# A change to a kernel

A Trainium2 kernel in Tile for eight cores. Each change is traced through the code before it is run; then its result is given, and at the end why.

## The inputs

From the reference program:

~~~python
D_MODEL = 1024
BATCH = 1
SEQ = 256
DEPTH = 1
RMS_EPS = 1e-6
NEG_INF = -1e30
SSD_EXPAND = 2
SSD_D_INNER = SSD_EXPAND * D_MODEL
SSD_HEAD_DIM = 64
SSD_N_HEADS = SSD_D_INNER // SSD_HEAD_DIM
SSD_N_GROUPS = 8
SSD_D_STATE = 128
SSD_CONV = 4
SSD_CHUNK = 128
SSD_GN = SSD_N_GROUPS * SSD_D_STATE
SSD_CONV_DIM = SSD_D_INNER + 2 * SSD_GN
ATT_HEAD_DIM = 64
ATT_N_HEADS = 16
ATT_WIDTH = ATT_N_HEADS * ATT_HEAD_DIM
MOBA_BLOCK = 256
MOBA_TOPK = 3
ATT_Q_BLOCK = 128
ROPE_THETA = 500000.0
ROT_DIM = ATT_HEAD_DIM // 4
FFN_HIDDEN = 2816
FFN_CONV = 3
IN_SIZES = (SSD_D_INNER, SSD_CONV_DIM, SSD_N_HEADS, ATT_WIDTH, ATT_WIDTH, ATT_WIDTH, 2 * D_MODEL)
IN_DIM = int(sum(IN_SIZES))
IN_OFFSETS = tuple(int(v) for v in np.cumsum(IN_SIZES)[:-1])
kernel_name = "hybrid_ssd_moba_convffn_block"
_drawn_inputs = setup_float32
def setup_float32(seed: int = 0) -> dict:
    key = jax.random.key(0)
    ks = jax.random.split(key, 20)
    f32 = jnp.float32
    def nrm(k, shape, scale):
        return jax.random.normal(k, shape, f32) * scale
    L = DEPTH
    dt0 = jnp.exp(jax.random.uniform(ks[5], (L, SSD_N_HEADS), f32, np.log(1e-3), np.log(1e-1)))
    return {
        "x": nrm(ks[0], (BATCH, SEQ, D_MODEL), 1.0),
        "norm1_w": 1.0 + nrm(ks[1], (L, D_MODEL), 0.02),
        "w_in": nrm(ks[2], (L, D_MODEL, IN_DIM), D_MODEL ** -0.5),
        "b_gate": nrm(ks[3], (L, 2 * D_MODEL), 0.01),
        "ssd_conv_w": nrm(ks[4], (L, SSD_CONV, SSD_CONV_DIM), SSD_CONV ** -0.5),
        "ssd_conv_b": nrm(ks[6], (L, SSD_CONV_DIM), 0.01),
        "ssd_dt_bias": dt0 + jnp.log(-jnp.expm1(-dt0)),
        "ssd_a_log": jnp.log(jax.random.uniform(ks[7], (L, SSD_N_HEADS), f32, 1.0, 16.0)),
        "ssd_d": 1.0 + nrm(ks[8], (L, SSD_N_HEADS), 0.01),
        "ssd_norm_w": 1.0 + nrm(ks[9], (L, SSD_D_INNER), 0.02),
        "w_ssd_proj": nrm(ks[10], (L, SSD_D_INNER, D_MODEL), SSD_D_INNER ** -0.5),
        "w_att_proj": nrm(ks[11], (L, ATT_WIDTH, D_MODEL), ATT_WIDTH ** -0.5),
        "w_out": nrm(ks[12], (L, D_MODEL, D_MODEL), D_MODEL ** -0.5),
        "norm2_w": 1.0 + nrm(ks[13], (L, D_MODEL), 0.02),
        "w_ffn_up": nrm(ks[14], (L, D_MODEL, 2 * FFN_HIDDEN), D_MODEL ** -0.5),
        "ffn_conv_w": nrm(ks[15], (L, FFN_CONV, FFN_HIDDEN), FFN_CONV ** -0.5),
        "ffn_conv_b": nrm(ks[16], (L, FFN_HIDDEN), 0.01),
        "w_ffn_down": nrm(ks[17], (L, FFN_HIDDEN, D_MODEL), FFN_HIDDEN ** -0.5),
        "norm_f_w": 1.0 + nrm(ks[18], (D_MODEL,), 0.02),
    }
def setup_float32(seed=0):
    import zlib
    import numpy as np
    out = dict(_drawn_inputs(seed))
    spreads = {}
    factors = {'norm1_w': 3.098,
     'b_gate': 8.0,
     'ssd_conv_b': 7.258,
     'ssd_d': 64.0,
     'ssd_norm_w': 5.329,
     'norm2_w': 3.991,
     'ffn_conv_b': 24.192,
     'norm_f_w': 8.43}
    for name, (base, spread) in spreads.items():
        noise = np.random.default_rng([zlib.crc32(name.encode()), seed]).standard_normal(out[name].shape)
        drawn = base * np.exp(spread * noise) if base else spread * noise
        out[name] = __import__('jax').numpy.asarray(drawn.astype(out[name].dtype))
    for name, factor in factors.items():
        out[name] = (out[name] * factor).astype(out[name].dtype)
    return out
def setup_inputs():
    return {k: jnp.asarray(v).astype(jnp.bfloat16) for k, v in setup_float32(0).items()}
~~~

## The kernel

This version passes the check below.

~~~python
from contextlib import ExitStack
import numpy as np
import ml_dtypes
from concourse import mybir, bass
SH8 = ("core_a", "core_b", "hbm")
G = [list(range(8))]
A = mybir.AluOpType
F = mybir.ActivationFunctionType
BF = mybir.dt.bfloat16
F32 = mybir.dt.float32
EPS = 1e-6
def input_shard_spec():
    return {
        "ssd_norm_w": (None, SH8),
        "ssd_a_log": (None, SH8),
        "ssd_d": (None, SH8),
        "ssd_dt_bias": (None, SH8),
        "w_ssd_proj": (None, None, SH8),
        "w_att_proj": (None, None, SH8),
        "w_out": (None, None, SH8),
        "ffn_conv_w": (None, None, SH8),
        "ffn_conv_b": (None, SH8),
        "w_ffn_down": (None, SH8, None),
    }
def _consts():
    i = np.arange(128)
    ident = (i[:, None] == i[None, :]).astype(np.float32)
    tri = (i[:, None] <= i[None, :]).astype(np.float32)
    strict = (i[:, None] > i[None, :]).astype(np.float32)
    ones = np.ones((128, 128), np.float32)
    neg = np.where(i[None, :] > i[:, None], -1e30, 0.0).astype(np.float32)
    perm = np.zeros((128, 128), np.float32)
    for h in range(2):
        for d in range(8):
            perm[h * 64 + d + 8, h * 64 + d] = -1.0
            perm[h * 64 + d, h * 64 + d + 8] = 1.0
    blk = (i[:64, None] // 4 == i[None, :64] // 4).astype(np.float32)
    fold = (3 + 4 * (i[:, None] % 16) == np.arange(67)[None, :]).astype(np.float32)
    inv = np.float32(500000.0) ** (-np.arange(0, 16, 2, dtype=np.float32) / np.float32(16))
    ang = np.arange(256, dtype=np.float32)[None, :] * inv[:, None]
    cos = np.ones((128, 256), np.float32)
    sin = np.zeros((128, 256), np.float32)
    for h in range(2):
        for half in range(2):
            cos[h * 64 + half * 8:h * 64 + half * 8 + 8] = np.cos(ang)
            sin[h * 64 + half * 8:h * 64 + half * 8 + 8] = np.sin(ang)
    rest = np.concatenate([tri, ones, tri, strict, neg, perm, cos, sin], axis=1)
    j = np.arange(64)
    res = [((i[:, None] % 16 == j[None, :] // 4) & (i[:, None] // 16 == 2 * (j[None, :] % 4) + o)).astype(np.float32) for o in range(2)]
    fold = np.concatenate([fold] + res, axis=1)
    return ident.astype(ml_dtypes.bfloat16), rest.astype(ml_dtypes.bfloat16), blk, fold.astype(ml_dtypes.bfloat16)
def kernel(tc, ins, outs):
    nc = tc.nc
    V, S, PL, PE, SP = nc.vector, nc.scalar, nc.gpsimd, nc.tensor, nc.sync
    c_id, c_rest, c_blk, c_fold = _consts()
    d_id = nc.inline_tensor(c_id, name="c_id")
    d_rest = nc.inline_tensor(c_rest, name="c_rest")
    d_blk = nc.inline_tensor(c_blk, name="c_blk")
    d_fold = nc.inline_tensor(c_fold, name="c_fold")
    with tc.sbuf_pool(name="sb", bufs=1) as sb, tc.psum_pool(name="ps", bufs=4) as pp:
        def T(shape, dtype, name):
            return sb.tile(shape, dtype, name=name)
        def bank(shape, dtype, name):
            nb[0] += 1
            tag = "b0" if nb[0] % 2 or nb[1] else "b1"
            return pp.tile(shape, dtype, name=name, tag=tag)
        nb = [0, 0]
        mm = PE.matmul
        att_all = [T([128, 8, 128], BF, f"att_all{t}") for t in range(2)]
        ssd_all = [T([128, 8, 256], BF, f"ssd_all{t}") for t in range(2)]
        mrg_all = [T([128, 8, 128], BF, f"mrg_all{t}") for t in range(2)]
        x1_all = T([128, 8, 256], BF, "x1_all")
        ss_all = T([128, 8, 2], F32, "ss_all")
        red = [T([128, 1024], BF, f"red{t}") for t in range(2)]
        res = T([128, 2, 128], BF, "res")
        fin = [T([64, 8, 256], BF, f"fin{t}") for t in range(2)]
        with tc.collective(
            replica_groups=G,
            shared_outs=[att_all[0][:], att_all[1][:], ssd_all[0][:], ssd_all[1][:], mrg_all[0][:], mrg_all[1][:], x1_all[:], ss_all[:], red[0][:], red[1][:], res[:], fin[0][:], fin[1][:]],
            sems=17,
        ) as cc, ExitStack() as es:
            def gather(dst, src, i, pat="R (q k) f -> S (R q) k f"):
                inc = cc.remote_dma_broadcast_einops(dst, src, remote_sem=cc.sems[i], repeat=pat, sizes={"k": 8} if "k" in pat else None)
                cc.wait_inc(cc.sems[i], inc, acquire=[dst])
            def row_diag(r, name):
                dg = T([128, 2, 2, 128], BF, "dg_" + name)
                rh = T([128, 2], BF, "rh_" + name)
                rl = T([128, 2], F32, "rl_" + name)
                V.tensor_copy(rh[:], r[:])
                for t in range(2):
                    V.tensor_scalar(dg[:, 0, t, :], ident[:], r[:, t:t + 1], None, A.mult)
                V.tensor_tensor(rl[:], r[:], rh[:], A.subtract)
                for t in range(2):
                    V.tensor_scalar(dg[:, 1, t, :], ident[:], rl[:, t:t + 1], None, A.mult)
                return dg
            def row_bcast(dg, name):
                ps = bank([128, 256], F32, "rs_" + name)
                for i in range(2):
                    mm(ps[:], lhsT=ones_b[:], rhs=dg[:, i, :, :], start=(i == 0), stop=(i == 1))
                return ps
            def warm(n):
                wb = bank([128, 512], F32, "warm")
                for _ in range(n):
                    mm(wb[:], lhsT=wsrc[:, 0:128], rhs=wsrc[:], start=True, stop=True)
                return wb
            def bc2(ap, n=2):
                return ap.unsqueeze(1).to_broadcast([ap.shape[0], n, ap.shape[1]])
            es.enter_context(tc.manual_schedule())
            x = T([128, 2, 1024], BF, "x")
            xin = ins["x"][0]
            ident = T([128, 128], BF, "ident")
            vec1 = T([8, 128], BF, "vec1")
            dtb = T([128, 4], BF, "dtb")
            alog = T([128, 4], BF, "alog")
            dcol = T([128, 2], BF, "dcol")
            rest = T([128, 768], BF, "rest")
            rope = T([128, 2, 256], BF, "rope")
            w_in = ins["w_in"][0]
            cw = ins["ssd_conv_w"][0]
            cb = ins["ssd_conv_b"]
            up = ins["w_ffn_up"][0]
            dn = ins["w_ffn_down"][0]
            nf = ins["norm_f_w"][:].rearrange("(c f) -> c f", c=4)
            es.enter_context(nc.allow_non_contiguous_dma(reason="small"))
            SP.dma_start(out=ident[:], in_=d_id[:, :])
            S.dma_start(out=x[:, 0, :], in_=xin[0:128, :])
            SP.dma_start(out=x[:, 1, :], in_=xin[128:256, :])
            wsrc = T([128, 512], BF, "wsrc")
            V.memset(wsrc[:], 0.0)
            lvec = T([6, 384], BF, "lvec")
            V.memset(lvec[:], 0.0)
            dum = T([128, 1], F32, "dum")
            V.memset(dum[:], 0.0)
            pid_v = V.partition_id()
            dumo = T([128, 1], F32, "dumo")
            S.activation(dumo[:], dum[:], F.Softplus)
            S.dma_start(out=vec1[:], in_=ins["norm1_w"][0].rearrange("(r c) -> r c", c=128))
            cvec = T([5, 4096], BF, "cvec")
            PL.dma_start(out=cvec[0:4, :], in_=cw)
            PL.dma_start(out=cvec[4:5, :], in_=cb[:, :])
            S.dma_start(out=dtb[:], in_=ins["ssd_dt_bias"][:, :].to_broadcast([128, 4]))
            PL.dma_start(out=alog[:], in_=ins["ssd_a_log"][:, :].to_broadcast([128, 4]))
            sdt = ins["ssd_d"].tensor if hasattr(ins["ssd_d"], "tensor") else ins["ssd_d"]
            pid = SP.partition_id()
            def wload(name, off, n):
                t = T([128, 8, n], BF, "w_" + name)
                SP.dma_start(out=t[:], in_=w_in[:, bass.ds(pid * n + off, n)].rearrange("(k p) c -> p k c", p=128))
                return t
            w_xs = T([128, 8, 256], BF, "w_xs")
            for k in range(0, 8, 4):
                SP.dma_start(out=w_xs[:, k:k + 4, :], in_=w_in[k * 128:k * 128 + 512, bass.ds(pid * 256 + 2048, 256)].rearrange("(k p) c -> p k c", p=128))
            w_dt = wload("dt", 6144, 4)
            w_z = wload("z", 0, 256)
            w_B = wload("B", 4096, 128)
            w_C = wload("C", 5120, 128)
            SP.dma_start(out=rest[:], in_=d_rest[:, 0:768])
            w_q = wload("q", 6176, 128)
            w_k = wload("k", 7200, 128)
            SP.dma_start(out=rope[:], in_=d_rest[:, 768:1280].rearrange("p (a b) -> p a b", a=2))
            w_v = wload("v", 8224, 128)
            SP.dma_start(out=lvec[0:3, 0:352], in_=ins["ffn_conv_w"][0])
            SP.dma_start(out=lvec[3:4, 0:352], in_=ins["ffn_conv_b"][:, :])
            SP.dma_start(out=lvec[4:5, 0:256].rearrange("k (a c) -> k a c", a=2),
                         in_=ins["b_gate"][:, :].rearrange("k (a c) -> k a c", a=2)[:, :, bass.ds(pid * 128, 128)])
            SP.dma_start(out=lvec[4:5, 256:384], in_=ins["norm2_w"][:, bass.ds(pid * 128, 128)])
            SP.dma_start(out=lvec[5:6, 0:256], in_=ins["ssd_norm_w"][:, :])
            w_gs = wload("gs", 9248, 128)
            w_ga = wload("ga", 10272, 128)
            w_ssd = T([128, 2, 8, 128], BF, "w_ssd")
            ssw = ins["w_ssd_proj"]
            for i in range(2):
                SP.dma_start(out=w_ssd[:, i, :, :].rearrange("p k c -> p (k c)"),
                             in_=bass.AP(tensor=ssw.tensor if hasattr(ssw, "tensor") else ssw, offset=i * 16384, ap=[[32768, 8], [1024, 16], [1, 1024]]))
            w_att = T([128, 8, 128], BF, "w_att")
            SP.dma_start(out=w_att[:], in_=ins["w_att_proj"][0].rearrange("(p k) c -> p k c", k=8))
            w_oc = T([128, 8, 128], BF, "w_oc")
            x_sl = T([128, 2, 128], BF, "x_sl")
            w_ua = T([128, 8, 352], BF, "w_ua")
            w_ug = T([128, 8, 352], BF, "w_ug")
            w_dn = T([128, 3, 1024], BF, "w_dn")
            fold = T([128, 195], BF, "fold")
            blk = T([64, 64], F32, "blk")
            nfw = T([64, 256], BF, "nfw")
            SP.dma_start(out=x_sl[:], in_=xin[:, bass.ds(pid * 128, 128)].rearrange("(t p) c -> p t c", p=128))
            def load_ua(k, n):
                SP.dma_start(out=w_ua[:, k:k + n, :], in_=up[k * 128:(k + n) * 128, bass.ds(pid * 352, 352)].rearrange("(k p) c -> p k c", p=128))
            def load_ug(k, n):
                SP.dma_start(out=w_ug[:, k:k + n, :], in_=up[k * 128:(k + n) * 128, bass.ds(pid * 352 + 2816, 352)].rearrange("(k p) c -> p k c", p=128))
            load_ua(0, 4)
            SP.dma_start(out=w_oc[:], in_=ins["w_out"][0].rearrange("(p k) c -> p k c", k=8))
            def touch(eng, w, k, src):
                (eng.copy if eng is S else eng.tensor_copy)(w[0:1, k, 0:2], src)
            def late_loads0():
                touch(V, w_ua, 4, ya[0:1, 254:256])
                load_ua(4, 2)
            def late_loads1(t):
                if t == 0:
                    touch(V, w_ua, 6, mg[0:1, 0:2])
                    load_ua(6, 2)
                else:
                    touch(V, w_ug, 0, mg[0:1, 254:256])
                    load_ug(0, 1)
            def late_loads3():
                touch(V, w_ug, 1, x1w[0:1, 0:2])
                load_ug(1, 2)
            def late_loads2():
                S.copy(w_ug[0:1, 3, 0:2], x1b[0:1, 254:256])
                load_ug(3, 3)
                load_ug(6, 2)
                SP.dma_start(out=w_dn[:, 0:2, :], in_=dn[0:256, :].rearrange("(k p) c -> p k c", p=128))
                SP.dma_start(out=w_dn[0:96, 2, :], in_=dn[256:352, :])
                SP.dma_start(out=blk[:], in_=d_blk[:, :])
                SP.dma_start(out=fold[:], in_=d_fold[:, :])
                SP.dma_start(out=nfw[:], in_=bass.AP(tensor=nf.tensor, offset=nf.offset, ap=[[0, 16], [256, 4], [1, 256]]))
            tri_ones = rest[:, 0:256]
            tri = rest[:, 0:128]
            ones = rest[:, 128:256]
            cbmask = rest[:, 0:384]
            strict = rest[:, 384:512]
            neg = rest[:, 512:640]
            perm = rest[:, 640:768]
            cos = rope[:, 0, :]
            sin = rope[:, 1, :]
            one_t = T([128, 1], F32, "one_t")
            V.memset(one_t[:], 1.0)
            epst = T([128, 1], F32, "epst")
            V.memset(epst[:], EPS)
            mhalf = T([128, 2], F32, "mhalf")
            V.memset(mhalf[:], -0.5)
            e_t = T([128, 4], F32, "e_t")
            V.memset(e_t[:], float(np.e))
            ones_b = T([128, 128], BF, "ones_b")
            V.memset(ones_b[:], 1.0)
            cin = T([128, 4, 260], BF, "cin")
            V.memset(cin[:, :, 0:4], 0.0)
            abuf = T([128, 3, 258], BF, "abuf")
            V.memset(abuf[:, :, 0:2], 0.0)
            warm(6)
            ss1 = T([128, 2], F32, "ss1")
            sh1 = T([128, 2, 2], F32, "sh1")
            junk0 = T([128, 1024], BF, "junk0")
            junk1 = T([128, 1024], BF, "junk1")
            xT = T([128, 8, 256], BF, "xT")
            tps = [bank([128, 2, 256], BF, "tp") for g in range(4)]
            vp = bank([128, 8], BF, "vp")
            for t in range(2):
                if t == 1:
                    PE.transpose(vp[:], vec1[:], ident[0:8, 0:8])
                for k in range(8):
                    PE.transpose(tps[k // 2][:, k % 2, t * 128:t * 128 + 128], x[:, t, k * 128:k * 128 + 128], ident[:])
            for t in range(2):
                V.scalar_tensor_tensor(junk1[:, 0:512], x[:, t, 0:512], 1.0, x[:, t, 0:512], A.mult, A.mult, accum_out=sh1[:, 0, t:t + 1])
                S.activation(junk0[:, 0:512], x[:, t, 512:1024], F.Square, accum_out=sh1[:, 1, t:t + 1])
            n1w = T([128, 8], F32, "n1w")
            V.tensor_copy(n1w[:], vp[:])
            cvs = T([5, 512], BF, "cvs")
            ms1 = T([128, 2], F32, "ms1")
            for kk in (2, 6):
                V.tensor_tensor(xT[:, kk:kk + 2, :], tps[kk // 2][:], n1w[:, kk:kk + 2].unsqueeze(2).to_broadcast([128, 2, 256]), A.mult)
            for kk in (0, 1, 4, 5):
                S.activation(xT[:, kk, :], tps[kk // 2][:, kk % 2, :], F.Copy, scale=n1w[:, kk:kk + 1])
            V.tensor_copy(cvs[:, 0:256], cvec[:, bass.ds(pid_v * 256, 256)])
            V.tensor_copy(cvs[:, 256:512].rearrange("k (a c) -> k a c", a=2),
                          cvec[:, 2048:4096].rearrange("k (a c) -> k a c", a=2)[:, :, bass.ds(pid_v * 128, 128)])
            PL.tensor_tensor(ss1[:], sh1[:, 0, :], sh1[:, 1, :], A.add)
            PL.tensor_scalar(ms1[:], ss1[:], 1.0 / 1024, EPS, A.mult, A.add)
            r1 = T([128, 2], F32, "r1")
            PL.tensor_tensor(r1[:], ms1[:], mhalf[:], A.pow)
            for t in range(2):
                PL.dma_start(out=dcol[:, t:t + 1], in_=bass.AP(tensor=sdt, offset=2 * t, ap=[[1, 2], [0, 64], [1, 1]]))
            dg1 = row_diag(r1, "n1")
            ea = T([128, 4], F32, "ea")
            PL.tensor_tensor(ea[:], e_t[:], alog[:], A.pow)
            KORD = (0, 2, 3, 1, 4, 6, 7, 5)
            def proj(dst, w, c0, n=128, part=(0, 8)):
                for i, k in list(enumerate(KORD))[part[0]:part[1]]:
                    mm(dst, lhsT=w[:, k, c0:c0 + n], rhs=xT[:, k, :], start=(i == 0), stop=(i == 7))
            def proj_tok(dst, w, ts=(0, 1)):
                for t in ts:
                    for k in range(8):
                        mm(dst[:, t, :], lhsT=xT[:, k, t * 128:t * 128 + 128], rhs=w[:, k, :], start=(k == 0), stop=(k == 7))
            pj0 = [bank([128, 256], F32, f"pj0{i}") for i in range(2)]
            for i, k in enumerate(KORD):
                for c in range(2):
                    mm(pj0[c][:], lhsT=w_xs[:, k, c * 128:c * 128 + 128], rhs=xT[:, k, :], start=(i == 0), stop=(i == 7))
            vcp = bank([128, 4, 6], BF, "vcp")
            for j in range(4):
                PE.transpose(vcp[:, j, 0:5], cvs[:, j * 128:j * 128 + 128], ident[0:5, 0:5])
            dp = bank([128, 2, 4], F32, "dp")
            proj_tok(dp, w_dt)
            vc = T([128, 4, 6], F32, "vc")
            V.tensor_copy(vc[:, :, 0:5], vcp[:, :, 0:5])
            rbp = row_bcast(dg1, "n1")
            zps = [bank([128, 256], F32, f"zp{i}") for i in range(2)]
            for i in range(2):
                proj(zps[i][:], w_z, i * 128)
            pB = bank([128, 256], F32, "pB")
            proj(pB[:], w_B, 0)
            rb = T([128, 256], F32, "rb")
            V.tensor_copy(rb[:], rbp[:])
            xb = T([128, 2, 4], F32, "xb")
            for t in range(2):
                V.scalar_tensor_tensor(xb[:, t, :], dp[:, t, :], r1[:, t:t + 1], dtb[:], A.mult, A.add)
            diag = T([128, 16, 128], BF, "diag")
            dt = T([128, 2, 4], F32, "dt")
            for tap in range(4):
                S.activation(diag[:, tap, :], ident[:], F.Copy, scale=vc[:, 0, tap:tap + 1])
                PL.tensor_tensor(diag[:, 8 + tap, :], ident[:], vc[:, 2, tap:tap + 1].to_broadcast([128, 128]), A.mult)
            S.activation(dt[:], xb[:], F.Softplus)
            S.activation(dumo[:], dum[:], F.Silu)
            V.tensor_tensor(cin[:, 0, 4:260], pj0[0][:], rb[:], A.mult)
            V.tensor_tensor(cin[:, 1, 4:260], pj0[1][:], rb[:], A.mult)
            for tap in range(4):
                V.tensor_scalar(diag[:, 4 + tap, :], ident[:], vc[:, 1, tap:tap + 1], None, A.mult)
            zz = T([128, 2, 256], BF, "zz")
            zs = T([128, 2, 256], BF, "zs")
            for i in range(2):
                V.tensor_tensor(zz[:, i, :], zps[i][:], rb[:], A.mult)
                S.activation(zs[:, i, :], zz[:, i, :], F.Silu)
            dA = T([128, 2, 4], F32, "dA")
            V.scalar_tensor_tensor(dA[:], dt[:], -1.0, ea[:].unsqueeze(1).to_broadcast([128, 2, 4]), A.mult, A.mult)
            cact = T([128, 4, 256], BF, "cact")
            def conv(j):
                cv = bank([128, 256], F32, "cv")
                for tap in range(4):
                    mm(cv[:], lhsT=diag[:, j * 4 + tap, :], rhs=cin[:, j, 1 + tap:257 + tap], start=(tap == 0), stop=(tap == 3))
                S.activation(cact[:, j, :], cv[:], F.Silu, bias=vc[:, j, 4:5])
            for tap in range(4):
                PL.tensor_tensor(diag[:, 12 + tap, :], ident[:], vc[:, 3, tap:tap + 1].to_broadcast([128, 128]), A.mult)
            diagD = T([128, 2, 128], BF, "diagD")
            for t in range(2):
                PL.tensor_tensor(diagD[:, t, :], ident[:], dcol[:, t:t + 1].to_broadcast([128, 128]), A.mult)
            R0 = T([128, 4, 256], BF, "R0")
            R1 = T([128, 4, 128], BF, "R1")
            LA = T([128, 4, 256], BF, "LA")
            LB = T([128, 4, 128], BF, "LB")
            qk = T([128, 2, 256], BF, "qk")
            sAs = []
            def r01(h):
                V.tensor_scalar(R0[:, h, :], tri_ones, dA[:, 0, h:h + 1], None, A.mult)
                V.tensor_scalar(R1[:, h, :], tri, dA[:, 1, h:h + 1], None, A.mult)
            def seg(hh):
                sA = bank([128, 2, 256], F32, "sA")
                mm(sA[:], lhsT=strict, rhs=R0[:, hh * 2:hh * 2 + 2, :], start=True, stop=False)
                mm(sA[:, :, 128:256], lhsT=ones, rhs=R1[:, hh * 2:hh * 2 + 2, :], start=False, stop=True)
                sAs.append(sA)
            V.tensor_tensor(cin[:, 2, 4:260], pB[:], rb[:], A.mult)
            conv(0)
            conv(1)
            r01(0)
            r01(1)
            r01(2)
            r01(3)
            pC = bank([128, 256], F32, "pC")
            proj(pC[:], w_C, 0)
            V.tensor_tensor(cin[:, 3, 4:260], pC[:], rb[:], A.mult)
            xdt = T([128, 2, 4, 64], BF, "xdt")
            xp = bank([128, 2, 256], BF, "xp")
            for t in range(2):
                for j in range(2):
                    PE.transpose(xp[:, t, j * 128:j * 128 + 128], cact[:, j, t * 128:t * 128 + 128], ident[:])
            for t in range(2):
                V.tensor_tensor(xdt[:, t], xp[:, t, :].rearrange("p (h e) -> p h e", h=4),
                                dt[:, t, :].unsqueeze(2).to_broadcast([128, 4, 64]), A.mult)
            conv(2)
            conv(3)
            seg(0)
            S.preload_act_table_set("natural_log_exp_and_others")
            seg(1)
            sB = bank([128, 4, 128], F32, "sB")
            mm(sB[:], lhsT=strict, rhs=R1[:], start=True, stop=True)
            S.activation(LB[:], sB[:], F.Exp)
            for hh in range(2):
                S.activation(LA[:, hh * 2:hh * 2 + 2, :], sAs[hh][:], F.Exp)
            MA = T([128, 4, 256], BF, "MA")
            MB = T([128, 4, 128], BF, "MB")
            t1 = T([128, 2, 256], BF, "t1")
            t2 = T([128, 2, 256], BF, "t2")
            qr = T([128, 2, 256], BF, "qr")
            rps = []
            def evac_qk(i, src):
                V.tensor_tensor(qk[:, i, :], src, rb[:], A.mult)
                PL.tensor_tensor(t1[:, i, :], qk[:, i, :], cos, A.mult)
            def rot_mm(i):
                if len(rps) == i:
                    rps.append(bank([128, 256], F32, "rp"))
                mm(rps[i][:], lhsT=perm, rhs=qk[:, i, :], start=True, stop=True)
            def rot(i):
                V.tensor_tensor(t2[:, i, :], rps[i][:], sin, A.mult)
                V.tensor_tensor(qr[:, i, :], t1[:, i, :], t2[:, i, :], A.add)
            cbp = bank([128, 384], F32, "cbp")
            mm(cbp[:, 0:256], lhsT=cact[:, 2, 0:128], rhs=cact[:, 3, :], start=True, stop=True)
            mm(cbp[:, 256:384], lhsT=cact[:, 2, 128:256], rhs=cact[:, 3, 128:256], start=True, stop=True)
            cbm = T([128, 384], BF, "cbm")
            V.tensor_tensor(cbm[:], cbp[:], cbmask, A.mult)
            PL.tensor_tensor(MB[:], LB[:], bc2(cbm[:, 256:384], 4), A.mult)
            qp = bank([128, 256], F32, "qp")
            proj(qp[:], w_q, 0)
            V.scalar_tensor_tensor(qk[:, 0, :], qp[:], 0.125, rb[:], A.mult, A.mult)
            PL.tensor_tensor(t1[:, 0, :], qk[:, 0, :], cos, A.mult)
            for hh in range(2):
                V.tensor_tensor(MA[:, hh * 2:hh * 2 + 2, :], LA[:, hh * 2:hh * 2 + 2, :], bc2(cbm[:, 0:256]), A.mult)
            kp = bank([128, 256], F32, "kp")
            proj(kp[:], w_k, 0, part=(0, 5))
            rot_mm(0)
            proj(kp[:], w_k, 0, part=(5, 8))
            V.tensor_tensor(qk[:, 1, :], kp[:], rb[:], A.mult)
            PL.tensor_tensor(t1[:, 1, :], qk[:, 1, :], cos, A.mult)
            V.tensor_tensor(t2[:, 0, :], rps[0][:], sin, A.mult)
            yz = T([128, 2, 256], BF, "yz")
            yw = T([128, 2, 256], BF, "yw")
            sq = T([128, 2, 256], BF, "sq")
            yps = []
            def y_mm(t):
                if len(yps) == t:
                    yps.append(bank([128, 256], F32, "yp"))
                yp = yps[t]
                mm(yp[:], lhsT=diagD[:, t, :], rhs=cact[:, t, :], start=True, stop=False, skip_group_check=True)
                for hh in range(2):
                    h = t * 2 + hh
                    mm(yp[hh * 64:hh * 64 + 64, :], lhsT=xdt[:, 0, h, :], rhs=MA[:, h, :], start=False, stop=False, skip_group_check=True)
                    mm(yp[hh * 64:hh * 64 + 64, 128:256], lhsT=xdt[:, 1, h, :], rhs=MB[:, h, :], start=False, stop=True, skip_group_check=True)
            y_mm(0)
            rps.append(bank([128, 256], F32, "rp"))
            yps.append(bank([128, 256], F32, "yp"))
            lvp = bank([128, 3, 6], BF, "lvp")
            scs = [[bank([128, 128 + 128 * t], F32, f"sc{t}{h}") for h in range(2)] for t in range(2)]
            def seed(t, h):
                mm(scs[t][h][:, t * 128:t * 128 + 128], lhsT=ident[:], rhs=neg, start=True, stop=False, skip_group_check=True)
            for j in range(3):
                PE.transpose(lvp[:, j, :], lvec[:, j * 128:j * 128 + 128], ident[0:6, 0:6])
            seed(0, 0)
            seed(0, 1)
            rot_mm(1)
            y_mm(1)
            seed(1, 0)
            seed(1, 1)
            vpj = bank([128, 2, 128], F32, "vpj")
            ssb = bank([128, 256], F32, "ssb")
            gtp = [bank([128, 256], F32, f"gtp{i}") for i in range(2)]
            V.tensor_tensor(yz[:, 0, :], yps[0][:], zs[:, 0, :], A.mult)
            V.tensor_tensor(t2[:, 1, :], rps[1][:], sin, A.mult)
            V.tensor_tensor(yz[:, 1, :], yps[1][:], zs[:, 1, :], A.mult)
            for i in range(2):
                V.tensor_tensor(qr[:, i, :], t1[:, i, :], t2[:, i, :], A.add)
            for t in range(2):
                S.activation(sq[:, t, :], yz[:, t, :], F.Square)
            vl = T([128, 3, 6], F32, "vl")
            V.tensor_copy(vl[:], lvp[:])
            hv = T([128, 3, 2], F32, "hv")
            V.tensor_scalar(hv[:], vl[:, :, 4:6], 0.5, None, A.mult)
            nm = T([128, 4], F32, "nm")
            rs = T([128, 4], F32, "rs")
            ri = T([128, 4], F32, "ri")
            P = [T([128, 2, 128 + 128 * t], BF, f"P{t}") for t in range(2)]
            def score(t):
                for h in range(2):
                    hs = slice(h * 64, h * 64 + 64)
                    mm(scs[t][h][:], lhsT=qr[hs, 0, t * 128:t * 128 + 128], rhs=qr[hs, 1, 0:128 + 128 * t], start=False, stop=True, skip_group_check=True)
            def vmm(t, k0, k1):
                for k in range(k0, k1):
                    mm(vpj[:, t, :], lhsT=xT[:, k, t * 128:t * 128 + 128], rhs=w_v[:, k, :], start=(k == 0), stop=(k == 7))
            vmm(0, 0, 8)
            mm(ssb[:], lhsT=ones, rhs=sq[:, 0, :], start=True, stop=False)
            proj(gtp[0][:], w_gs, 0, part=(0, 1))
            mm(ssb[:], lhsT=ones, rhs=sq[:, 1, :], start=False, stop=True)
            score(0)
            score(1)
            vv = T([128, 2, 128], BF, "vv")
            def vevac(t):
                S.activation(vv[:, t, :], vpj[:, t, :], F.Copy, scale=r1[:, t:t + 1])
            vevac(0)
            vmm(1, 0, 8)
            lgs = T([128, 256], F32, "lgs")
            rgb = T([128, 256], BF, "rgb")
            S.activation(lgs[:], ssb[:], F.Ln, bias=epst[:], scale=1.0 / 256)
            S.activation(rgb[:], lgs[:], F.Exp, scale=-0.5)
            yn = [T([128, 2, 128], BF, f"yn{t}") for t in range(2)]
            def expo(t, h):
                S.activation(P[t][:, h, :], scs[t][h][:], F.Exp, bias=nm[:, t * 2 + h:t * 2 + h + 1], accum_out=rs[:, t * 2 + h:t * 2 + h + 1])
            def ynorm(t):
                ts = slice(t * 128, t * 128 + 128)
                V.tensor_tensor(yn[t][:], yw[:, :, ts], bc2(rgb[:, ts]), A.mult)
                if t == 0:
                    gather(ssd_all[0][:], yn[0][:].rearrange("p i f -> p (i f)"), 1)
                else:
                    gather(ssd_all[1][:, :, 0:128], yn[1][:, 0, :], 7)
            for t in range(2):
                V.tensor_scalar(yw[:, t, :], yz[:, t, :], vl[:, t, 5:6], None, A.mult)
            def negmax(t, h):
                V.tensor_reduce(nm[:, t * 2 + h:t * 2 + h + 1], scs[t][h][:], mybir.AxisListType.X, A.max, negate=True)
            negmax(0, 0)
            negmax(0, 1)
            negmax(1, 0)
            ynorm(0)
            negmax(1, 1)
            ynorm(1)
            for t in range(2):
                for h in range(2):
                    expo(t, h)
            ptA = bank([128, 2, 128], BF, "ptA")
            ptB = [bank([128, 2, 128], BF, f"ptB{h}") for h in range(2)]
            avps = [bank([128, 128], F32, f"avp{t}") for t in range(2)]
            psd = [bank([128, 128], F32, f"psd{t}") for t in range(2)]
            PTA = T([128, 2, 128], BF, "PTA")
            PTB = T([128, 2, 2, 128], BF, "PTB")
            gg = T([128, 2, 256], F32, "gg")
            th = T([128, 2, 256], BF, "th")
            gt = T([128, 2, 256], BF, "gt")
            ya = T([128, 256], BF, "ya")
            def psd_mm(t, k0, k1):
                for k in range(k0, k1):
                    mm(psd[t][:], lhsT=w_ssd[:, k // 8, k % 8, :], rhs=ssd_all[t][:, k % 8, k // 8 * 128:k // 8 * 128 + 128], start=(k == 0), stop=(k == 15))
            def pnorm(t, h):
                u = t * 2 + h
                V.tensor_scalar(P[t][:, h, :], P[t][:, h, :], ri[:, u:u + 1], None, A.mult)
            def ptB_mm(h):
                for b in range(2):
                    PE.transpose(ptB[h][:, b, :], P[1][:, h, b * 128:b * 128 + 128], ident[:])
            def avout(t):
                V.tensor_copy(ya[:, t * 128:t * 128 + 128], avps[t][:])
                gather(att_all[t][:], ya[:, t * 128:t * 128 + 128], [0, 11][t])
            V.reciprocal(ri[:, 0:2], rs[:, 0:2])
            pnorm(0, 0)
            pnorm(0, 1)
            vevac(1)
            S.activation(dumo[:], dum[:], F.Silu)
            V.reciprocal(ri[:, 2:3], rs[:, 2:3])
            proj(gtp[0][:], w_gs, 0, part=(1, 8))
            proj(gtp[1][:], w_ga, 0, part=(0, 5))
            for h in range(2):
                PE.transpose(ptA[:, h, :], P[0][:, h, :], ident[:])
            pnorm(1, 0)
            V.tensor_copy(PTA[:], ptA[:])
            V.reciprocal(ri[:, 3:4], rs[:, 3:4])
            proj(gtp[1][:], w_ga, 0, part=(5, 8))
            for h in range(2):
                hs = slice(h * 64, h * 64 + 64)
                mm(avps[0][hs, :], lhsT=vv[:, 0, hs], rhs=PTA[:, h, :], start=True, stop=True, skip_group_check=True)
            ptB_mm(0)
            pnorm(1, 1)
            avout(0)
            gather(ssd_all[1][:, :, 128:256], yn[1][:, 1, :], 16)
            V.tensor_copy(PTB[:, 0, :, :], ptB[0][:])
            ptB_mm(1)
            V.tensor_copy(PTB[:, 1, :, :], ptB[1][:])
            V.tensor_tensor(gg[:, 0, :], gtp[0][:], rb[:], A.mult)
            psd_mm(0, 0, 4)
            for h in range(2):
                hs = slice(h * 64, h * 64 + 64)
                for b in range(2):
                    mm(avps[1][hs, :], lhsT=vv[:, b, hs], rhs=PTB[:, h, b, :], start=(b == 0), stop=(b == 1), skip_group_check=True)
            avout(1)
            V.tensor_tensor(gg[:, 1, :], gtp[1][:], rb[:], A.mult)
            late_loads0()
            ms = T([128, 256], BF, "ms")
            pas = [bank([128, 128], F32, f"pa{t}") for t in range(2)]
            ma = T([128, 256], BF, "ma")
            mg = T([128, 256], BF, "mg")
            for t in range(2):
                ts = slice(t * 128, t * 128 + 128)
                if t == 0:
                    psd_mm(0, 4, 16)
                    psd_mm(1, 0, 3)
                else:
                    psd_mm(1, 3, 16)
                for i in range(2):
                    S.activation(th[:, i, ts], gg[:, i, ts], F.Tanh, bias=hv[:, i, 0:1], scale=0.5)
                    V.tensor_scalar(gt[:, i, ts], th[:, i, ts], 0.5, 0.5, A.mult, A.add)
                for k in range(8):
                    mm(pas[t][:], lhsT=w_att[:, k, :], rhs=att_all[t][:, k, :], start=(k == 0), stop=(k == 7))
                V.tensor_tensor(ms[:, ts], psd[t][:], gt[:, 0, ts], A.mult)
                V.tensor_tensor(ma[:, ts], pas[t][:], gt[:, 1, ts], A.mult)
                V.tensor_tensor(mg[:, ts], ms[:, ts], ma[:, ts], A.add)
                gather(mrg_all[t][:], mg[:, ts], [2, 12][t])
                late_loads1(t)
            wb = warm(2)
            fdiag = T([96, 3, 96], BF, "fdiag")
            for tap in range(3):
                V.tensor_scalar(fdiag[:, tap, :], ident[0:96, 0:96], vl[0:96, 2, tap:tap + 1], None, A.mult)
            nb[0] += nb[0] % 2
            x1ps = [bank([128, 128], F32, f"x1p{t}") for t in range(2)]
            for t in range(2):
                mm(x1ps[t][:], lhsT=x_sl[:, t, :], rhs=ident[:], start=True, stop=False)
            x1w = T([128, 256], BF, "x1w")
            sq2 = T([128, 256], BF, "sq2")
            x1b = T([128, 256], BF, "x1b")
            ssp = bank([128, 2], F32, "ssp")
            for t in range(2):
                ts = slice(t * 128, t * 128 + 128)
                for k in range(8):
                    mm(x1ps[t][:], lhsT=w_oc[:, k, :], rhs=mrg_all[t][:, k, :], start=False, stop=(k == 7))
                if t == 0:
                    for _ in range(2):
                        mm(wb[:], lhsT=wsrc[:, 0:128], rhs=wsrc[:], start=True, stop=True)
                V.tensor_scalar(x1w[:, ts], x1ps[t][:], vl[:, 2, 4:5], None, A.mult)
                gather(x1_all[:, :, ts], x1w[:, ts], [3, 13][t], "R p f -> S p R f")
                if t == 0:
                    late_loads3()
                S.activation(sq2[:, ts], x1ps[t][:], F.Square)
                S.copy(x1b[:, ts], x1ps[t][:])
            xtp = bank([128, 2, 128], BF, "xtp")
            xr = T([128, 2, 128], BF, "xr")
            PE.transpose(xtp[:, 0, :], x1b[:, 0:128], ident[:])
            late_loads2()
            aps = []
            cps = [128, 128, 96]
            rbp2 = bank([128, 256], F32, "rs_n2")
            for j in range(3):
                aps.append(bank([128, 256], F32, "ap"))
            def up_half(j, t, k0=0, k1=8):
                ts = slice(t * 128, t * 128 + 128)
                n = cps[j]
                for k in range(k0, k1):
                    mm(aps[j][0:n, ts], lhsT=w_ua[:, k, j * 128:j * 128 + n], rhs=x1_all[:, k, ts], start=(t == 0 and k == 0), stop=(k == 7), skip_group_check=True)
            up_half(0, 0, 0, 4)
            for u in range(2):
                mm(ssp[:, u:u + 1], lhsT=sq2[:, u * 128:u * 128 + 128], rhs=ones[:, 0:1], start=True, stop=True)
            sss = T([128, 2], F32, "sss")
            V.tensor_scalar(sss[:], ssp[:], 128 * EPS, 1.0 / 1024, A.add, A.mult)
            gather(ss_all[:], sss[:], 4, "R p f -> S p R f")
            ss2 = T([128, 2], F32, "ss2")
            V.tensor_reduce(ss2[:], ss_all[:].rearrange("p r t -> p t r"), mybir.AxisListType.X, A.add)
            r2 = T([128, 2], F32, "r2")
            dg2 = T([128, 2, 128], BF, "dg2")
            PL.tensor_tensor(r2[:], ss2[:], mhalf[:], A.pow)
            S.activation(dg2[:, 0, :], ident[:], F.Copy, scale=r2[:, 0:1])
            V.tensor_scalar(dg2[:, 1, :], ident[:], r2[:, 1:2], None, A.mult)
            sa = T([128, 3, 256], BF, "sa")
            cu = T([128, 2, 2, 256], BF, "cu")
            gn = T([128, 3, 256], BF, "gn")
            hid = T([128, 3, 256], BF, "hid")
            cps = [128, 128, 96]
            rb2 = T([128, 256], F32, "rb2")
            def up_mm(dst, w, j, k0=0, k1=8):
                n = cps[j]
                for k in range(k0, k1):
                    mm(dst[0:n, :], lhsT=w[:, k, j * 128:j * 128 + n], rhs=x1_all[:, k, :], start=(k == 0), stop=(k == 7))
            def taps01(j):
                for tap in range(2):
                    S.activation(cu[:, tap, j, :], abuf[:, j, tap:tap + 256], F.Copy, scale=vl[:, j, tap:tap + 1])
            def tap2(j):
                V.scalar_tensor_tensor(cu[:, 0, j, :], abuf[:, j, 2:258], vl[:, j, 2:3], cu[:, 0, j, :], A.mult, A.add)
            def add(j):
                V.tensor_tensor(cu[:, 1, j, :], cu[:, 0, j, :], cu[:, 1, j, :], A.add)
                S.activation(sa[:, j, :], cu[:, 1, j, :], F.Silu, bias=vl[:, j, 3:4])
            def evac(j):
                n = cps[j]
                V.tensor_tensor(abuf[0:n, j, 2:258], aps[j][0:n, :], rb2[0:n, :], A.mult)
            gps = []
            def gate_mm(j):
                gps.append(bank([128, 256], F32, "gpf"))
                up_mm(gps[j], w_ug, j)
            def gate(j):
                n = cps[j]
                V.tensor_tensor(gn[0:n, j, :], gps[j][0:n, :], rb2[0:n, :], A.mult)
            def hidden(j):
                n = cps[j]
                V.tensor_tensor(hid[0:n, j, :], sa[0:n, j, :], gn[0:n, j, :], A.mult)
            def down(j, t, cs=(0, 1)):
                n = cps[j]
                for c in cs:
                    mm(dps[t][c][:], lhsT=hid[0:n, j, t * 128:t * 128 + 128], rhs=w_dn[0:n, j, c * 512:c * 512 + 512], start=(j == 0), stop=(j == 2))
            up_half(0, 0, 4, 8)
            PE.transpose(xtp[:, 1, :], x1b[:, 128:256], ident[:])
            S.copy(xr[:], xtp[:])
            inc = cc.remote_dma_broadcast_einops(res[:], xr[:], remote_sem=cc.sems[14], rearrange="R (S q) t f -> S (R q) t f")
            cc.wait_inc(cc.sems[14], inc, acquire=[res[:]])
            up_half(1, 0)
            up_half(2, 0)
            up_half(0, 1)
            up_half(1, 1)
            mm(rbp2[:], lhsT=ones_b[:], rhs=dg2[:], start=True, stop=True)
            up_half(2, 1)
            V.tensor_copy(rb2[:], rbp2[:])
            evac(0)
            taps01(0)
            evac(1)
            taps01(1)
            evac(2)
            gate_mm(0)
            cv = bank([96, 256], F32, "cvf")
            gate_mm(1)
            nb[0] += 1
            for tap in range(3):
                mm(cv[:], lhsT=fdiag[:, tap, :], rhs=abuf[0:96, 2, tap:tap + 256], start=(tap == 0), stop=(tap == 2))
            gate_mm(2)
            tap2(0)
            gate(0)
            add(0)
            S.activation(sa[0:96, 2, :], cv[:], F.Silu, bias=vl[0:96, 2, 3:4])
            tap2(1)
            hidden(0)
            add(1)
            gate(1)
            hidden(1)
            gate(2)
            hidden(2)
            nb[1] = 1
            dps = [[pp.tile([128, 512], F32, name=f"dp{t}{c}", tag="b1") for c in range(2)] for t in range(2)]
            S.preload_act_table_set("natural_log_exp_and_others")
            down(0, 0)
            down(0, 1)
            down(1, 0)
            down(2, 0)
            for c in range(2):
                for j in range(1, 3):
                    down(j, 1, (c,))
            part = T([128, 2, 1024], BF, "part")
            def scatter(t, lo, hi, i):
                inc = cc.remote_dma_broadcast_einops(
                    red[t][:, lo:hi], part[:, t, lo:hi], remote_sem=cc.sems[i], rearrange="R (S q) f -> S (R q) f")
                cc.wait_inc(cc.sems[i], inc, acquire=[red[t][:, lo:hi]])
            for t in range(2):
                V.tensor_copy(part[:, t, 0:512], dps[t][0][:])
                scatter(t, 0, 512, [5, 8][t])
                S.copy(part[:, t, 512:1024], dps[t][1][:])
                scatter(t, 512, 1024, [15, 9][t])
            fps = [bank([64, 256], F32, f"fp{t}") for t in range(2)]
            def fold_mm(t, c):
                mm(fps[t][:], lhsT=fold[:, 3 - c:67 - c], rhs=red[t][:, c * 256:c * 256 + 256], start=False, stop=(c == 3), skip_group_check=True)
            s4 = T([64, 2], F32, "s4")
            fj = T([64, 2, 256], F32, "fj")
            q3 = T([64, 2], F32, "q3")
            r3 = T([64, 2], F32, "r3")
            fo = T([64, 2, 256], BF, "fo")
            bps = []
            def sumsq(t):
                S.activation(fj[:, t, :], fps[t][:], F.Square, accum_out=s4[:, t:t + 1])
                bps.append(bank([64, 1], F32, "bp"))
                mm(bps[t][:], lhsT=blk[:], rhs=s4[:, t:t + 1], start=True, stop=True)
            def finish(t):
                S.activation(q3[:, t:t + 1], bps[t][:], F.Ln, bias=epst[0:64, :], scale=1.0 / 1024)
                S.activation(r3[:, t:t + 1], q3[:, t:t + 1], F.Exp, scale=-0.5)
                V.scalar_tensor_tensor(fo[:, t, :], fps[t][:], r3[:, t:t + 1], nfw[:], A.mult, A.mult)
                gather(fin[t][:], fo[:, t, :], [6, 10][t], "R p f -> S p R f")
            for t in range(2):
                for o in range(2):
                    mm(fps[t][:, o * 128:o * 128 + 128], lhsT=fold[:, 67 + o * 64:131 + o * 64], rhs=res[:, t, :], start=(o == 0), stop=False, skip_group_check=True)
            for c in range(4):
                fold_mm(0, c)
            for c in range(2):
                fold_mm(1, c)
            sumsq(0)
            finish(0)
            for c in range(2, 4):
                fold_mm(1, c)
            sumsq(1)
            finish(1)
            for t in range(2):
                SP.dma_start(
                    out=bass.AP(tensor=outs[0].tensor if hasattr(outs[0], "tensor") else outs[0], offset=t * 131072, ap=[[256, 64], [16384, 8], [1, 256]]),
                    in_=fin[t][:])
~~~

## The check

Each version is built for the chip and then run in the instruction-level simulator with its race detector on. The run must end, and the outputs must be finite and agree with the reference within bounds. A version can fail by a data race, a semaphore race, a deadlock, NaN or inf, wrong values, a read of memory that it has not written, or a refusal by the build. The simulator fills memory that was never written with NaN and refuses most reads of bytes that still belong to an earlier tile. Tile gives a tile its slot at its first write; tiles of one tag take their slots in the order in which the code first writes them, while other ready work may be reordered; a deadlock over slots is found when the kernel is built. The race detector takes semaphore waits and drains, with what follows from them, as order. Queue order serves between TensorE's matmuls and transposes, except in the row-tile case below; on another engine it does not order a compute instruction's write after an earlier compute instruction's read, whatever the distance. It also counts as data races, when nothing orders them, two engines on one PSUM bank and 32-partition quadrant, reads included; two matmuls from different row tiles of one tiling mode into one bank and quadrant; and two Pool instructions in which different Q7 cores both read or both write the same 16 partitions, the cores being counted from each operand's start partition. A wait on an engine's compute instruction covers its earlier compute instructions. Most reads of SBUF or PSUM bytes last written under another tensor's name are refused, padding included.

## Change 1, to the kernel above

~~~diff
--- before.py
+++ after.py
@@ -2,6 +2,7 @@
 import numpy as np
 import ml_dtypes
 from concourse import mybir, bass
+from concourse.replica_groups import get_cc_xor_peer_info
 SH8 = ("core_a", "core_b", "hbm")
 G = [list(range(8))]
 A = mybir.AluOpType
@@ -733,7 +734,6 @@
                 S.activation(q3[:, t:t + 1], bps[t][:], F.Ln, bias=epst[0:64, :], scale=1.0 / 1024)
                 S.activation(r3[:, t:t + 1], q3[:, t:t + 1], F.Exp, scale=-0.5)
                 V.scalar_tensor_tensor(fo[:, t, :], fps[t][:], r3[:, t:t + 1], nfw[:], A.mult, A.mult)
-                gather(fin[t][:], fo[:, t, :], [6, 10][t], "R p f -> S p R f")
             for t in range(2):
                 for o in range(2):
                     mm(fps[t][:, o * 128:o * 128 + 128], lhsT=fold[:, 67 + o * 64:131 + o * 64], rhs=res[:, t, :], start=(o == 0), stop=False, skip_group_check=True)
@@ -747,6 +747,15 @@
                 fold_mm(1, c)
             sumsq(1)
             finish(1)
+            for arm in tc.SwitchCoreId([mybir.EngineType.Pool], n=128):
+                rank = arm.logical % 8
+                peer = get_cc_xor_peer_info(arm.logical, rank)
+                for t in range(2):
+                    cc.remote_dma(fin[t][:, rank, :], fo[:, t, :], remote_sem=cc.sems[[6, 10][t]], pid=peer.peer_pid, routing_id=peer.peer_routing_id, dma_engine_mask=peer.peer_dma_mask)
+                if rank == 0:
+                    inc = sum(bin(get_cc_xor_peer_info(arm.logical + r, r).peer_dma_mask).count("1") for r in range(8))
+                    for t in range(2):
+                        cc.wait_inc(cc.sems[[6, 10][t]], inc, acquire=[fin[t][:]])
             for t in range(2):
                 SP.dma_start(
                     out=bass.AP(tensor=outs[0].tensor if hasattr(outs[0], "tensor") else outs[0], offset=t * 131072, ap=[[256, 64], [16384, 8], [1, 256]]),
~~~

### Trace

1. The diff, by hunk.
   - Hunk 1 imports `get_cc_xor_peer_info`.
   - Hunk 2 removes `gather(fin[t][:], fo[:, t, :], [6, 10][t], "R p f -> S p R f")` from `finish(t)`. With it go the broadcast and the `cc.wait_inc` on sems 6 and 10 that acquired `fin[t]`.
   - Hunk 3 adds, after `finish(1)`, a Pool `SwitchCoreId` of 128 arms. Each arm issues two `cc.remote_dma` transfers of `fo[:, t, :]` into `fin[t][:, rank, :]`. Only arms with `rank == 0` wait on sems 6 and 10. No PSUM bank or pool tag changes.

2. Shapes. `fo[:, t, :]` is 64 partitions by 256 bf16, and `fin[t]` is [64, 8, 256], so `fin[t][:, rank, :]` is also 64 by 256. Ranks 0, 3 and 7 give middle indices 0, 3 and 7, all inside 8. Source and destination are SBUF of one dtype. The Trainium skill's DMA page ties casts to the GpSimd path and bars DMA from PSUM; neither condition arises here.

3. Who is the peer? The call is `get_cc_xor_peer_info(arm.logical, rank)`. By its name it takes a core and an XOR offset.
   - Logical 0: rank 0, 0 xor 0 = 0, itself.
   - Logical 3: rank 3, 3 xor 3 = 0.
   - Logical 7: 7 xor 7 = 0.
   - Logical 11, in a later group of eight: rank 3, 11 xor 3 = 8, that group's first core.

   Every core therefore sends to the first core of its group. For one `t`, that core receives eight disjoint slices covering `fin[t]` in full.

4. Does the count on the receiver match? The arm with rank 0 sums the set bits of `peer_dma_mask` over `get_cc_xor_peer_info(arm.logical + r, r)` for r = 0 to 7. Those are the same calls the eight senders make: for r = 3, logical 3 with offset 3. If each engine in a mask posts one increment, the wait equals the total of all eight senders and cannot be met by a subset. The body of `remote_dma` is left out, so the unit of its increment is not shown. Sem 6 serves only t = 0 and sem 10 only t = 1; `gather` calls elsewhere use 0 to 4, 7, 11 to 13 and 16, while the scatters use 5, 8, 9, 14 and 15. No other increment meets these waits.

5. Is `fo` complete before it is sent? `V.scalar_tensor_tensor(fo[:, t, :], ...)` writes it in `finish(0)` and `finish(1)`, both earlier in the code. The new reads are on the Pool queue, and Tile orders them against the Vector writes through the tile's access history. `fo` has no later writer, so a send still in flight reads stable bytes.

6. On rank 0, what orders the final store? `acquire=[fin[t][:]]` stands behind both waits, and the SP `dma_start` reading `fin[t][:]` follows in the code. The dependency on the acquired tile carries the order from Pool to SP. That side closes.

7. On rank 3, who writes its own `fin[t]` before the store? Its arm sends `fo` to logical 0's `fin[t][:, 3, :]`; the local buffer is not the destination. No peer equals logical 3, since step 3 sends everything to logical 0. The `if rank == 0` block is skipped, so nothing is awaited either.

8. Does the store run on rank 3? The last loop, `for t in range(2): SP.dma_start(out=..., in_=fin[t][:])`, stands outside the arms and has no rank condition. On ranks 1 to 7 it copies all 64 × 8 × 256 elements of both `fin` tiles. These bytes were never written there, and the simulator fills such memory with NaN. Seven of eight cores thus place NaN in their copy of the output. `input_shard_spec` names inputs only, and the printed code gives no sign that one core alone holds the result. Whether the check compares only the first core is not printed.

9. Weighing. Shapes, peers, semaphore separation and rank 0's order hold together, and `fo` is stable. The fault met on every schedule is the unconditional store of unwritten `fin` on ranks 1 to 7. A DMA carries the fill without refusal unless those bytes are counted as another tile's, so NaN in an output is the likelier form than a refused read. The forecast is a failure by NaN, with some room for a pass should only rank 0's output be compared.

Verdict before the run: it produces NaN or inf (chance of passing: 32 in 100).

### Result

The version read memory that it had not written, or went out of bounds.

~~~text
concourse.bass_interp.WorkerFailure: Worker process crashed during simulation: 2 (exit code 1), 3 (exit code 1), 4 (exit code 1), 5 (exit code 1), 7 (exit code 1), 8 (exit code 1)
Worker 2 raised RuntimeError: Attempt to read data for sbuf tensor fin0_111 (id: 17) accessed memory that's uninitialized
(The other workers' errors are in this exception's `raised`, and on stderr.)
~~~

## Why change 1 failed

Another version passed the same check. Against the failing version:

~~~diff
--- before.py
+++ after.py
@@ -620,12 +620,14 @@
             sss = T([128, 2], F32, "sss")
             V.tensor_scalar(sss[:], ssp[:], 128 * EPS, 1.0 / 1024, A.add, A.mult)
             gather(ss_all[:], sss[:], 4, "R p f -> S p R f")
+            V.memset(fin[0][:], 0.0)
             ss2 = T([128, 2], F32, "ss2")
             V.tensor_reduce(ss2[:], ss_all[:].rearrange("p r t -> p t r"), mybir.AxisListType.X, A.add)
             r2 = T([128, 2], F32, "r2")
             dg2 = T([128, 2, 128], BF, "dg2")
             PL.tensor_tensor(r2[:], ss2[:], mhalf[:], A.pow)
             S.activation(dg2[:, 0, :], ident[:], F.Copy, scale=r2[:, 0:1])
+            V.memset(fin[1][:], 0.0)
             V.tensor_scalar(dg2[:, 1, :], ident[:], r2[:, 1:2], None, A.mult)
             sa = T([128, 3, 256], BF, "sa")
             cu = T([128, 2, 2, 256], BF, "cu")
~~~

The removed `gather(fin[t][:], fo[:, t, :], [6, 10][t], ...)` filled `fin` on every core; the passing kernel was protected by it. In the new arms `get_cc_xor_peer_info(arm.logical, rank)` makes every core send to its group's rank 0, so seven cores of eight receive nothing in `fin`. The final `SP.dma_start(... in_=fin[t][:])` lies outside the arms and runs on all eight.

No wait holds it back for data on ranks 1 to 7. Here `cc.wait_inc` only declares a count, and a dependent after the join waits for the largest count over the arms, the join padding the arms that announced less. On ranks 1 to 7 the padding therefore satisfies the store without data. It then reads unwritten `fin0_111`, and the simulator refuses. The message names the tensor, not the instruction; the store is likely, being the only printed local read of `fin`. Six workers are listed, not seven; the message does not explain the seventh.

The rule comes from the check and the message: a `dma_start` such as this store may not read unwritten bytes. `V.memset(fin[0][:], 0.0)` and `V.memset(fin[1][:], 0.0)` write them first. That silences the check: ranks 1 to 7 store zeros, not the result, while rank 0 was complete already.

On a chip (not run) those ranks would copy leftover bytes to outputs where the accepted version has zeros; rank 0 is unharmed, so only the checker objects.

The trace in hindsight. The cause was right but the predicted form was not: step 9 expected NaN in an output, and the message is a refused read. Step 7 decided it.

Step 8, "place NaN in their copy of the output": the read was refused first. Step 9, "without refusal unless those bytes are counted as another tile's": refused as uninitialized under their own name, `fin0`. Step 7, "nothing is awaited either": after the join the store waits for the largest count, which padding meets. Step 6, "carries the order from Pool to SP": here `wait_inc` executes nothing on Pool; the store itself waits. Step 1, "Only arms with `rank == 0` wait on sems 6 and 10", has the same error: those arms only announce the counts.

Step 3's peer reading and step 4's unit rested on unprinted bodies. Step 8's doubt is settled: zeros from ranks 1 to 7 passed.

To carry over. When a broadcast is replaced by sends to one core, check on each other core which line writes the buffer before any unconditional store reads it; a count announced in one arm, padded at the join, shows no arrival of data there.
